# A change to a kernel

A Trainium2 kernel in raw Bass. Each change is traced through the code before it is run; then its result is given, and at the end why.

## The inputs

From the reference program:

~~~python
D_MODEL = 1024
BATCH = 1
SEQ = 256
DEPTH = 4
N_MIXERS = 3
HEAD_DIM = 64
N_HEADS = 12
MIX_WIDTH = N_HEADS * HEAD_DIM
N_MEM = 256
N_MEM_HEADS = 4
MEM_WIDTH = N_MEM_HEADS * HEAD_DIM
ROPE_DIM = HEAD_DIM // 4
ROPE_THETA = 500000.0
POS_OFFSET_RANGE = 8192
IDX_HEADS = 8
IDX_DIM = 64
TOPK_MAX = 256
QBLOCK_A = 64
DIL_PAIRS = ((128, 1), (512, 4), (2048, 16))
B_GROUP_HEADS = 4
B_V_DIM = MIX_WIDTH // B_GROUP_HEADS
MOBA_BLOCK = 256
MOBA_TOPK = 3
QBLOCK_C = 16
D_FF = -(-8 * D_MODEL // (3 * 256)) * 256
ALPHA = (2 * DEPTH) ** 0.25
BETA = (8 * DEPTH) ** -0.25
LN_EPS = 1e-5
WIDTH_A = 3 * MIX_WIDTH + IDX_HEADS * IDX_DIM + IDX_HEADS + IDX_DIM + MEM_WIDTH
WIDTH_BC = 3 * MIX_WIDTH + MEM_WIDTH
DEPTH_2 = 2
PLE_DIM = 256
DA_HEADS = 4
DA_V = 2 * HEAD_DIM
DA_QK = DA_HEADS * 2 * HEAD_DIM
DA_WIDTH = DA_HEADS * DA_V
MLA_HEADS = 8
MLA_NOPE = 64
MLA_ROPE = 32
MLA_V = 64
MLA_Q_RANK = 256
MLA_KV_RANK = 128
MLA_WIDTH = MLA_HEADS * MLA_V
SW_HEADS = 8
SW_KV_HEADS = 2
def setup_inputs(seed=0):
    out = dict(first_inputs(seed))
    for name, value in second_inputs(seed + 1).items():
        if name != "x":
            out[name + "_2"] = value
    return out
def setup_inputs(seed=0):
    import zlib
    import numpy as np
    out = dict(_drawn_inputs(seed))
    spreads = {}
    factors = {'mem_ln_g': 8.0,
     'idx_kn_g': 5.959,
     'idx_kn_b': 6.708,
     'mla_q_norm_2': 5.75,
     'mla_kv_norm_2': 2.772,
     'sw_sinks_2': 5.228}
    for name, (base, spread) in spreads.items():
        noise = np.random.default_rng([zlib.crc32(name.encode()), seed]).standard_normal(out[name].shape)
        drawn = base * np.exp(spread * noise) if base else spread * noise
        out[name] = __import__('jax').numpy.asarray(drawn.astype(out[name].dtype))
    for name, factor in factors.items():
        out[name] = (out[name] * factor).astype(out[name].dtype)
    return out
~~~

## The kernel

This version passes the check below. Parts that the changes do not touch are left out, as marked.

~~~python
import math
from contextlib import ExitStack
import numpy as np
import concourse.bass as bass
from concourse import mybir
F32 = mybir.dt.float32
F32R = mybir.dt.float32r
I32 = mybir.dt.int32
ALU = mybir.AluOpType
ACT = mybir.ActivationFunctionType
AX = mybir.AxisListType
P = 128
T = 2
N = T * P
D = 1024
DEPTH = 4
HD = 64
# ... lines 18 to 23 left out
ALPHA = (2 * DEPTH) ** 0.25
LN_EPS = 1e-5
RMS_EPS = 1e-6
DEPTH_2 = 2
# ... lines 28 to 30 left out
REL_BUCKETS = 32
NEG = -1e30
SENTINEL = -3e38
SCALE = HD ** -0.5
MLA_SCALE = MLA_K ** -0.5
CAUSAL = 384
FULL = 512
REL_ROW = 384
CHUNK = 512
# ... lines 40 to 43 left out
CROSS = 120
PROLOGUE = 14
BANKS = [[(0,), (2,)], [(1,), (3,)]]
# ... lines 47 to 57 left out
    half = REL_BUCKETS // 2
# ... lines 59 to 89 left out
def column_chunks(start, stop):
    return [(c, min(CHUNK, stop - c)) for c in range(start, stop, CHUNK)]
class Task:
    def __init__(self, eng, kind, it, cost, sem, after, prio, lat, room, inc):
        self.eng = eng
        self.kind = kind
        self.it = it
        self.cost = cost
        self.sem = sem
        self.after = [k for k in after if k is not None]
        self.prio = prio
        self.lat = lat
        self.room = room
        self.inc = inc
        self.seq = 0
        self.n = 0
        self.begin = None
        self.end = None
        self.left = 0
        self.at = 0.0
        self.then = []
        self.release = None
        self.slot = None
        self.held = []
class Batch:
    def __init__(self, moves, dst, split, fed, clear):
        self.moves = moves
        self.dst = dst
        self.split = split
        self.fed = fed
        self.clear = clear
        self.turn = None
        self.hi = None
        self.take = None
class Chunk:
    def __init__(self, acts, k_tiles, col, width, how, dst, eng, clear):
        self.acts = acts
        self.k_tiles = k_tiles
        self.col = col
        self.width = width
        self.how = how
        self.dst = dst
        self.eng = eng
        self.clear = clear
        self.units = []
        self.take = [None, None]
        self.gate = [None, None]
class Unit:
    def __init__(self, u, k0, nk, row, chunk, weight):
        self.u = u
        self.k0 = k0
        self.nk = nk
        self.row = row
        self.chunk = chunk
        self.weight = weight
        self.load = None
        self.split = None
        self.low = None
        self.mm = [None, None]
        self.fed = [None, None]
class Step:
    def __init__(self, q, k, v, out, width=CAUSAL, dv=HD, scale=SCALE, flavour="plain", mask=None,
                 heads_out=None, bias_row=0, block=1, layer=0, mask_at=None):
        self.q = q
        self.k = k
        self.v = v
        self.out = out
        self.width = width
        self.dv = dv
        self.scale = scale
        self.flavour = flavour
        self.mask = mask
        self.heads_out = heads_out
        self.bias_row = bias_row
        self.block = block
        self.layer = layer
        self.mask_at = mask_at
        self.maps = len(q)
        self.turns = 1 if flavour in ("dilated", "differential") else len(q)
        self.s = 0
        self.i = 0
        self.qk = []
        self.fed = []
        self.clear = []
        self.scores = None
        self.logits = None
        self.top = None
        self.probs = None
        self.combine = None
        self.normal = [None, None]
        self.turn = [None, None]
        self.take = [None, None]
        self.values = None
        self.out_hi = None
        self.outputs = None
        self.before = None
        self.before2 = None
class IndexGroup:
    def __init__(self, t, heads, src):
# ... lines 189 to 200 stand in the diff
        self.g = g
        self.b = b
        self.load = None
# ... lines 204 to 210 stand in the diff
        self.layer = layer
        self.src = src
        self.dst = dst
# ... lines 214 to 220 stand in the diff
    def __init__(self):
        self.tasks = []
        self.units = []
        self.gains = []
        self.steps = []
        self.fed = {"x": [[None] * 8 for _ in range(T)], "h": [[None] * (FF // P) for _ in range(T)],
                    "s": [[None] * 4 for _ in range(T)], "mixed": [[None] * 8 for _ in range(T)]}
        self.used = {"x": [None, None], "s": [None, None]}
        self.order = {}
        self.gain_slot = [0, 0]
    def task(self, eng, kind, it, cost, sem, after=(), prio=1, lat=0, room=None, inc=1):
        k = Task(eng, kind, it, cost, sem, after, prio, lat, room, inc)
        k.seq = len(self.tasks)
        self.tasks.append(k)
        return k
# ... lines 236 to 238 left out
        ready = {e: [] for e in clock}
# ... lines 240 to 302 left out
        slot = g.j % 2
# ... lines 304 to 306 left out
        g.load = self.task("SP", "gain", g, 1000 * (2 if name_b else 1), None, after=free, lat=6000)
        self.gains.append(g)
        return g
    def split_batch(self, moves, dst, fed, clear=()):
        b = Batch(moves, dst, True, fed, [c for c in clear if c is not None])
        b.turn = self.task("PE", "turn_in", b, 110 * len(moves), "t_ready", [*fed, *b.clear], prio=0,
                           room=("tps", [(0,), (1,)]))
        b.hi = self.task("ACT", "batch_hi", b, 590, "t_hi", [b.turn, *b.clear], prio=0)
        b.take = self.task("DVE", "take", b, 690, "t_taken", [b.hi], prio=0)
        b.turn.release = b.take
        return b
    def tile_batches(self, source, k0, nk, dst, d0, t, fed, clear=()):
        out = []
        for k in range(0, nk, 4):
            m = min(4, nk - k)
            b = self.split_batch([(source, t, (k0 + k + j) * P, P) for j in range(m)], (dst, d0 + k, m, P, t), fed, clear)
            for j in range(m):
                self.fed[dst][t][d0 + k + j] = b.take
            out.append(b)
        return out
    def head_batches(self, source, cols, width, dst, d0, fed, clear=()):
# ... lines 328 to 338 left out
    def open_chunk(self, weight, k_tiles, acts, spec, fed=((), ()), clear=((), ()), banks=None, hold=((), ()),
                   rows=None, gains=None):
        col, width, how, dst = spec
        eng = "ACT" if how in ("silu", "sigmoid") else "DVE"
        ch = Chunk(acts, k_tiles, col, width, how, dst, eng, [[c for c in clear[t] if c is not None] for t in range(T)])
        banks = banks or BANKS
        base = 2 if acts == "s2" else 0
        name = "s" if acts == "s2" else acts
        for k0 in range(0, k_tiles, UK):
# ... lines 348 to 356 left out
            for t in range(T):
# ... lines 358 to 370 left out
                u.mm[t] = self.task("PE", "products", (u, t), 3 * nk * pe_cost(width), "mm_done", after,
                                    prio=1 + t, room=room)
# ... lines 373 to 379 stand in the diff
            ch.gate[t] = fed[t][0] if fed[t] else None
            if name in ("x", "mixed"):
# ... lines 382 to 385 left out
    def attention(self, steps, qk, score_banks, clear=()):
        for i, s in enumerate(steps):
# ... lines 388 to 392 left out
            b1, b2 = s.before, s.before2
            wide = s.width * s.maps
            s.scores = self.task("PE", "scores", s, 450 * s.maps, "scores_ready", s.qk, prio=0,
                                 room=("acc", score_banks))
            after = [s.scores, s.mask_at]
            if b2 is not None:
                after += [b2.turn[b2.turns - 1], b2.combine]
            s.logits = self.task("DVE", "logits", s, 160 + 1.03 * wide, "logits_ready", after, prio=0)
            s.scores.release = s.logits
            s.top = self.task("DVE", "maxima", s, 320 + 1.03 * wide + (1400 if s.flavour == "sinks" else 0),
                              "max_ready", [s.logits], prio=0)
            s.probs = self.task("ACT", "exponentials", s, 580 * s.maps + 0.83 * wide, "probs_ready", [s.top], prio=0)
            cost = {"differential": 4500, "dilated": 1300, "sinks": 450}.get(s.flavour, 200)
# ... lines 406 to 433 left out
    def stage(self, cost, fn, fed, prio=1, **kw):
        return self.task("DVE", "stage", Stage(fn, fed, **kw), cost, "stage", fed, prio=prio)
def plan(w):
    p = Plan()
    def lin(weight, k_tiles, acts, specs, **kw):
# ... lines 439 to 458 stand in the diff
        mem_chunks += lin(w["w_mem_kv"][l], 8, "x", [(0, 512, "mem_kv", l)])
    for l in range(DEPTH):
# ... lines 461 to 470 left out
    rel.release = rel_rows
    rel_saved = p.task("ACT", "save_rel_rows", rel_rows, 500, "rel_rows_saved", [rel_rows], lat=25000, inc=16)
    lambdas = p.task("DVE", "table_lambda", trig, 1500, "lambda_done", [trig])
    last_values = None
    u_clear = [saved]
    for l in range(DEPTH):
        kind, j = l % 3, l // 3
        width = 3144 if kind == 0 else 2560
        qm = 2888 if kind == 0 else 2304
        win = (w["w_in_a"], w["w_in_b"], w["w_in_c"])[kind][j]
        src = ("U", width, 0)
# ... lines 482 to 484 left out
        def copy(cols, **kw):
            return lin(win, 8, "x", [(c, n, "copy", (src, c)) for c, n in cols], clear=[u_clear] * T, **kw)
        mask = None
        if kind == 0:
# ... lines 489 to 493 left out
            chunks = copy([(0, 512), (512, 512), (1024, 512)])
            groups = []
            for t in range(T):
                per_bank = 512 // (P * (t + 1))
                for h in range(0, IDXH, 2 * per_bank):
# ... lines 499 to 516 stand in the diff
            clear_qk = [groups[-1].turn]
        else:
            chunks = copy([(0, 512), (512, 512), (1024, 512)])
            rope = p.stage(10500, "rope_heads", [*takes(chunks), lambdas], src=src)
# ... lines 521 to 560 left out
        if kind == 1:
            out = lin(w["w_out"][l], 8, "mixed", spec[:1], banks=[[(3,)], [(0,), (1,), (2,)]], hold=[[], [scored]])
# ... lines 563 to 569 stand in the diff
        for i, (c, n) in enumerate(widths):
            silu = lin(w["w_gate_up"][l], 8, "x", [(c, n, "silu", ("G",))],
                       clear=[[up.take[t]] if up else [last_values] for t in range(T)])[0]
            up = lin(w["w_gate_up"][l], 8, "x", [(FF + c, n, "up", i)], fed=[[silu.take[t]] for t in range(T)],
                     clear=[[turned[t]] for t in range(T)])[0]
            for t in range(T):
                turned[t] = p.tile_batches("H", 0, n // P, "h", c // P, t, [up.take[t]])[-1].turn
# ... lines 577 to 592 stand in the diff
            for ci, (c, n) in enumerate(column_chunks(0, D)):
                out += lin(win, 8, "x", [(C_G + D * i + c, n, "sigmoid", ("tmp", D, c))],
                           clear=[[ch.take[t] for ch in clear[ci:ci + 1]] if clear else [h_turned[t]] for t in range(T)], **kw)
            return out
        def copy(src, at, cols, how="copy", clear=(), **kw):
            return lin(win, 8, "x", [(c, n, how, (src, at + c - cols[0][0])) for c, n in cols],
                       clear=[[*u_clear, *clear]] * T, **kw)
# ... lines 600 to 629 left out
        used = p.used["s"]
# ... lines 631 to 656 left out
        _, branch_b = branch(w["w_br_b_2"], qm, gates, False, [mixed_b])
# ... lines 658 to 671 left out
        _, branch_c = branch(w["w_br_c_2"], sw, gates, False, [mixed_c])
        for t in range(T):
            for half in range(2):
                p.tile_batches("Y", 4 * half, 4, "x", 4 * half, t, [branch_c[half].take[t]], [p.used["x"][t]])
        used = p.used["s"]
# ... lines 677 to 695 stand in the diff
    return p
def build(nc, a, out):
    p = plan(a)
    order = p.order
    rel_rows = nc.dram_tensor("rel_rows", [BIAS_HEADS, P, REL_ROW], F32, kind="Internal").ap()
    mem_kv = nc.dram_tensor("mem_kv", [DEPTH, P, T * 512], F32, kind="Internal").ap()
    with ExitStack() as ctx:
        def sb(name, shape, dt=F32):
            return ctx.enter_context(nc.sbuf_tensor(name, shape, dt))
        def sem(name):
            return ctx.enter_context(nc.semaphore(name))
# ... lines 707 to 712 left out
        ctx.enter_context(nc.sbuf_tensor("raw_or_lo", [P, RAW, UK, CHUNK], F32))
# ... lines 714 to 717 left out
        tmp = sb("tmp", [P, T * D])
        gain = sb("gain", [P, 2, 2, D])
        ident = sb("ident", [P, P])
        knorm = sb("knorm", [P, 2, 2, HD])
# ... lines 722 to 728 left out
        stats = sb("stats", [P, T, 2, 6])
        small = sb("small", [P, 10, 16])
# ... lines 731 to 735 left out
        with att:
            def sba(name, shape, dt=F32):
                return att.enter_context(nc.sbuf_tensor(name, shape, dt))
# ... lines 739 to 749 left out
        ctx.enter_context(nc.sbuf_tensor("attention_or_ffn", [P, 7488 + 4096 + 6 * CAUSAL + 1024], F32))
        first = ExitStack()
# ... lines 752 to 761 left out
        ctx.enter_context(nc.sbuf_tensor("first_or_second", [P, 4 * CAUSAL + 2 * CAUSAL + T * 512 + T * P], F32))
        sT_hi = ctx.enter_context(nc.sbuf_tensor("sT_hi", [P, 4, N], F32R))
        sT_lo = ctx.enter_context(nc.sbuf_tensor("sT_lo", [P, 4, N], F32R))
        acc = ctx.enter_context(nc.psum_tensor("acc", [P, 4, 512], F32))
        tps = ctx.enter_context(nc.psum_tensor("tps", [P, 2, 512], F32))
        ops = ctx.enter_context(nc.psum_tensor("ops", [P, 2, 512], F32))
        S = {n: sem(n) for n in (
            "ident_landed", "prologue_landed", "x_landed", "mem_landed", "lambda_terms", "lambda_exp", "lambda_done",
            "angles", "trig_done", "rel_ready", "rel_rows_made", "rel_rows_saved", "mem_kv_saved",
            "mem_kv_landed", "bias_landed", "ple_landed", "out_landed", "hi_ready", "lo_ready",
# ... lines 772 to 778 stand in the diff
        def rows(src):
            if src == "x":
                return x[:]
            if src == "tmp":
                return tmp[:].rearrange("p (t c) -> p t c", t=T)
            if src == "H":
                return H[:]
            if src == "Y":
                return gain[:, :, 1, :]
            if src == "KI":
                return KI[:].rearrange("p (t c) -> p t c", t=T)
            if src == "MKV":
                return MKV[:].rearrange("p (t c) -> p t c", t=T)
            name, cols, off = src
            buf = {"U": U, "tmp": tmp}[name]
            return buf[:, off:off + T * cols].rearrange("p (t c) -> p t c", t=T)
# ... lines 795 to 877 left out
        def _(pool):
# ... lines 879 to 884 left out
            def normalise(s, j):
                lg = step_logits(s)
                pool.wait_ge(S["combined"], s.combine.n)
# ... lines 888 to 898 left out
        def _(act):
            def split_unit(u):
                act.wait_ge(unit_landed[u.u % RAW], 16 * (u.u // RAW + 1))
                if u.u >= SPLIT:
                    act.wait_ge(S["mm_done"], p.units[u.u - SPLIT].mm[1].n)
                nc.scalar.copy(w_hi[:, u.u % SPLIT, 0:u.nk, 0:u.chunk.width],
                               raw[:, u.u % RAW, 0:u.nk, 0:u.chunk.width]).then_inc(S["hi_ready"], 1)
            def batch_hi(b):
                act.wait_ge(S["t_ready"], b.turn.n)
                for c in b.clear:
                    act.wait_ge(S["mm_done"], c.n)
# ... lines 910 to 915 stand in the diff
                if ch.how == "silu":
                    fn = ACT.Silu
                    if ch.dst[0] == "G":
                        dst = G[:, t, 0:ch.width]
                    else:
                        src, col = ch.dst
# ... lines 922 to 937 stand in the diff
                if s.flavour == "sinks":
                    nc.scalar.activation(sink_exp[:, slot, :], sink_exp[:, slot, :], ACT.Exp)
                for m in range(1 if s.flavour == "dilated" else s.maps):
                    for t in range(T):
                        part = lg[:, :, tile_cols(s, t)] if s.flavour == "dilated" else lg[:, m, tile_cols(s, t)]
# ... lines 943 to 946 left out
            def normalise(s, j):
                lg = step_logits(s)
                act.wait_ge(S["combined"], s.combine.n)
# ... lines 950 to 963 left out
            for k in order["ACT"]:
                if k.kind == "split":
                    split_unit(k.it)
                elif k.kind == "batch_hi":
                    batch_hi(k.it)
                elif k.kind == "evict":
# ... lines 970 to 975 stand in the diff
                    normalise(*k.it)
                elif k.kind == "output_hi":
# ... lines 978 to 982 left out
                elif k.kind == "table_sin":
                    act.wait_ge(S["lambda_terms"], 1)
                    nc.scalar.activation(small[:, 0, 4:8], small[:, 0, 0:4], ACT.Exp).then_inc(S["lambda_exp"], 1)
# ... lines 986 to 992 left out
                elif k.kind == "save_mem_kv":
                    l, ch = k.it
                    for t in range(T):
                        act.wait_ge(S["acc_taken_dve"], ch.take[t].n)
                    act.dma_start(mem_kv[l], U[:, 1024 * l:1024 * l + 1024]).then_inc(S["mem_kv_saved"], 16)
                elif k.kind == "load_mem_kv":
                    l, used = k.it
                    if used is None:
                        act.wait_ge(S["mem_kv_saved"], 16 * DEPTH)
# ... lines 1002 to 1144 left out
        def _(dve):
            v = nc.vector
            chain = [0]
            def link(ins):
                chain[0] += 1
                ins.then_inc(S["dve_chain"], 1)
                dve.wait_ge(S["dve_chain"], chain[0])
            def rsqrt(y, var, a1, a2):
# ... lines 1153 to 1173 stand in the diff
                    ins = v.bn_aggr(mean_var[:, 2 * i:2 * i + 2], stats[:, i, 0:-(-width // 512), :])
                link(ins)
# ... lines 1176 to 1220 stand in the diff
                cs = trig[:, 1, :, f0:f0 + half].unsqueeze(2).to_broadcast([P, T, n, half])
                sn = trig[:, 0, :, f0:f0 + half].unsqueeze(2).to_broadcast([P, T, n, half])
# ... lines 1223 to 1229 left out
            def table_angles():
# ... lines 1231 to 1234 left out
                v.tensor_reduce(small[:, 0, 0:4], pr.rearrange("p l f d -> p (l f) d"), AX.X,
                                ALU.add).then_inc(S["lambda_terms"], 1)
# ... lines 1237 to 1269 left out
            def gains(g):
                slot = g.j % 2
                dve.wait_ge(gain_landed[slot], g.need)
                return gain[:, slot, 0, :], gain[:, slot, 1, :]
            def take_batch(b):
# ... lines 1275 to 1279 left out
                else:
                    dve.wait_ge(S["t_ready"], b.turn.n)
# ... lines 1282 to 1285 left out
            def take_half(ch, t):
                ps = acc[:, ch.units[0].mm[t].slot[0], 0:ch.width]
                dve.wait_ge(S["mm_done"], ch.units[-1].mm[t].n)
                for c in ch.clear[t]:
                    dve.wait_ge(S[c.sem], c.n)
                if ch.how == "copy":
                    src, col = ch.dst
                    ins = v.tensor_copy(rows(src)[:, t, col:col + ch.width], ps)
                elif ch.how == "mem_kv":
                    l = ch.dst
# ... lines 1296 to 1305 stand in the diff
                elif ch.how in ("branch_first", "branch"):
                    dve.wait_ge(S["acc_taken_act"], ch.gate[t].n)
                    c = slice(ch.dst, ch.dst + ch.width)
                    y, gate = rows("Y")[:, t, c], rows("tmp")[:, t, c]
# ... lines 1310 to 1315 left out
            def index_add(gr):
                wi = rows(gr.src)[:, :, 2816:2816 + IDXH]
                w = P * (gr.t + 1)
# ... lines 1319 to 1326 stand in the diff
                        ins = v.scalar_tensor_tensor(out=dst, in0=relu, scalar=weight, in1=dst,
                                                     op0=ALU.mult, op1=ALU.add)
                    if h != gr.heads[-1]:
                        link(ins)
                ins.then_inc(S["index_added"], 1)
                dve.wait_ge(S["index_added"], gr.add.n)
            def top_k(rounds, done):
# ... lines 1334 to 1343 left out
                if rounds[1] < TOPK // 8:
                    v.memset(small[:, 7, 0:1], 0.0).then_inc(done, 1)
                    return
                link(v.tensor_scalar(selected[:], scores[:], SENTINEL, NEG, ALU.not_equal, ALU.mult))
                v.tensor_tensor(selected[:], selected[:], masks[:, 0, :], ALU.add).then_inc(done, 1)
            def do_stage(st):
                done = S["stage"]
                for f in st.fed:
# ... lines 1352 to 1370 stand in the diff
                    for i in range(T):
# ... lines 1372 to 1378 stand in the diff
                    rope(r[:, :, 2304:2816].rearrange("p t (n d) -> p t n d", d=HD), IDXH, 0, 8)
                    wi = r[:, :, 2816:2816 + IDXH]
                    v.tensor_scalar(wi, wi, (IDXH * HD) ** -0.5, None, ALU.mult).then_inc(done, 1)
                elif fn == "rope_heads":
                    rope(rows(st.src)[:, :, 0:2 * MIX].rearrange("p t (n d) -> p t n d", d=HD), 2 * HEADS, 0, 8)
# ... lines 1384 to 1404 stand in the diff
                    sq = L[:, 0:1024].rearrange("p (t c) -> p t c", t=T)
                    link(v.tensor_tensor(sq, o, o, ALU.mult))
# ... lines 1407 to 1415 left out
                    v.tensor_tensor(o, o, rows(st.src)[:, :, 1536:2048], ALU.mult).then_inc(done, 1)
                elif fn == "gate_mixed":
                    o = rows(st.src)[:, :, 0:512]
                    src, col = st.z
                    v.tensor_tensor(o, o, rows(src)[:, :, col:col + 512], ALU.mult).then_inc(done, 1)
                elif fn == "latent_norm":
# ... lines 1422 to 1429 stand in the diff
                    heads = rows(st.src).rearrange("p t (n d) -> p t n d", d=MLA_K)
                    rope(heads[:, :, :, HD:MLA_K], MLA_H, 8, 16)
                    v.memset(small[:, 7, 0:1], 0.0).then_inc(done, 1)
                elif fn == "latent_keys":
# ... lines 1434 to 1439 left out
                    ins.then_inc(done, 1)
                elif fn == "twice_keys":
# ... lines 1442 to 1445 left out
                    ins.then_inc(done, 1)
# ... lines 1447 to 1459 left out
            def logits(s):
                lg = step_logits(s)
                if s.mask_at is not None:
                    dve.wait_ge(S[s.mask_at.sem], s.mask_at.n)
                if s.before2 is not None:
                    dve.wait_ge(S["t_ready"], s.before2.turn[s.before2.turns - 1].n)
                dve.wait_ge(S["scores_ready"], s.scores.n)
                b0 = s.scores.slot[0]
                ps = acc[:, b0:b0 + s.maps, 0:s.width]
                if s.width == FULL:
                    ins = v.tensor_scalar(lg, ps, s.scale, None, ALU.mult)
                else:
# ... lines 1472 to 1585 left out
~~~

## The check

Each version is built for the chip and then run in the instruction-level simulator with its race detector on. The run must end, and the outputs must be finite and agree with the reference within bounds. A version can fail by a data race, a semaphore race, a deadlock, NaN or inf, wrong values, a read of memory that it has not written, or a refusal by the build. The simulator fills memory that was never written with NaN and refuses most reads of bytes that still belong to an earlier tile. The race detector takes semaphore waits and drains, with what follows from them, as order. Queue order serves between TensorE's matmuls and transposes, except in the row-tile case below; on another engine it does not order a compute instruction's write after an earlier compute instruction's read, whatever the distance. It also counts as data races, when nothing orders them, two engines on one PSUM bank and 32-partition quadrant, reads included; two matmuls from different row tiles of one tiling mode into one bank and quadrant; and two Pool instructions in which different Q7 cores both read or both write the same 16 partitions, the cores being counted from each operand's start partition. A wait on an engine's compute instruction covers its earlier compute instructions. Most reads of SBUF or PSUM bytes last written under another tensor's name are refused, padding included.

## Change 1, to the kernel above

~~~diff
--- before.py
+++ after.py
@@ -189,12 +189,10 @@
         self.t = t
         self.heads = heads
         self.src = src
-        self.at = 0
         self.qk = []
         self.turn = None
         self.relu = None
         self.add = None
-        self.before2 = None
 class Gain:
     def __init__(self, j, g, b):
         self.j = j
@@ -204,7 +202,8 @@
         self.need = 0
         self.rest = None
 class Stage:
-    def __init__(self, fn, fed, t=None, layer=None, src=None, dst=None, low=None, z=None, gain=None, part=None):
+    def __init__(self, fn, fed, t=None, layer=None, src=None, dst=None, low=None, z=None, gain=None, half=None,
+                 banks=None, keep=False):
         self.fn = fn
         self.fed = fed
         self.t = t
@@ -214,7 +213,9 @@
         self.low = low
         self.z = z
         self.gain = gain
-        self.part = part
+        self.half = half
+        self.banks = banks
+        self.keep = keep
 def pe_cost(width):
     return width / 2.4 + 14
 class Plan:
@@ -373,7 +374,7 @@
             self.units.append(u)
             ch.units.append(u)
         for t in range(T):
-            cost = {"residual": 1400, "branch": 1400}.get(how, 150 + width * (0.88 if eng == "ACT" else 1.05))
+            cost = {"residual": 1400, "stats": 700, "branch": 1400}.get(how, 150 + width * (0.88 if eng == "ACT" else 1.05))
             ch.take[t] = self.task(eng, "evict", (ch, t), cost, "acc_taken_act" if eng == "ACT" else "acc_taken_dve",
                                    [ch.units[-1].mm[t], *fed[t], *ch.clear[t]], prio=0)
             ch.units[0].mm[t].release = ch.take[t]
@@ -439,20 +440,29 @@
         return [p.open_chunk(weight, k_tiles, acts, spec, **kw) for spec in specs]
     def takes(chunks):
         return [ch.take[t] for ch in chunks for t in range(T)]
-    def norm_tiles(fn, rest, gain, fed, source, after_half=None, cost=(4000, 1600)):
-        rests, seconds = [], []
+    def norm_tiles(fn, gain, fed, source, chunks=None, keep=False, also=((), ()), scale=2400, apply=1600):
+        done = []
         for t in range(T):
-            one = p.stage(cost[0], fn, [gain.load, *fed[t]], prio=0, t=t, gain=gain)
-            two = p.stage(cost[1], rest, [one], prio=0, t=t, gain=gain)
-            rests.append(two)
-            if source is not None:
-                p.tile_batches(source, 0, 4, "x", 0, t, [one], [p.used["x"][t]])
-                p.tile_batches(source, 4, 4, "x", 4, t, [two], [p.used["x"][t]])
-        gain.rest = rests
-        return rests
+            banks = [ch.units[0].mm[t] for ch in chunks] if chunks else None
+            st = dict(t=t, gain=gain, banks=banks, keep=keep)
+            first = p.stage(scale, fn + "_scale", fed[t], prio=0, **st)
+            halves = []
+            for half in range(2):
+                one = p.stage(apply, fn, [gain.load, first, *also[t]], prio=0, half=half, **st)
+                halves.append(one)
+                if chunks and not keep:
+                    banks[half].release = one
+                if source is not None:
+                    p.tile_batches(source, 4 * half, 4, "x", 4 * half, t, [one], [p.used["x"][t]])
+            done.append(halves)
+        gain.rest = [halves[1] for halves in done]
+        return done
+    def keep_rows(chunks, done):
+        return [[p.task("ACT", "keep_x", (chunks[i].units[0].mm[t], t, i, done[t][i]), 600, "x_kept", [done[t][i]],
+                        prio=0) for i in range(2)] for t in range(T)]
     mem = p.task("SP", "mem", None, 3000, "mem_landed", lat=2500, inc=16)
     g = p.gain("mem_ln_g", "mem_ln_b", None)
-    norm_tiles("mem_norm", "norm_rest", g, [[mem]] * T, "tmp", cost=(5400, 1600))
+    norm_tiles("mem_norm", g, [[mem]] * T, "tmp", scale=3800)
     mem_chunks = []
     saved = None
     for l in range(DEPTH):
@@ -499,18 +509,15 @@
                     for half in range(2):
                         groups.append(IndexGroup(t, list(range(h + half, h + 2 * per_bank, 2)), src))
             for i, gr in enumerate(groups):
-                gr.before2 = groups[i - 2] if i >= 2 else None
                 gr.qk = qk
-                gr.at = i % 2
                 gr.turn = p.task("PE", "index", gr, 900, "index_ready", [b.take for b in qk], prio=0,
                                  room=("ops", [(0,), (1,)]))
-                gr.relu = p.task("ACT", "index_relu", gr, 600, "index_relu",
-                                 [gr.turn, gr.before2.add if gr.before2 else None], prio=0)
-                gr.turn.release = gr.relu
-                gr.add = p.task("DVE", "index_add", gr, 700 * len(gr.heads), "index_added",
-                                [gr.relu, groups[i - 1].add if i else None, ri], prio=1)
-            rope = p.stage(10500, "rope_heads", [*takes(chunks), lambdas, groups[-1].add], src=src)
-            best = p.stage(8000, "top_k", [groups[-1].add, rope, rel_saved], src=(0, 4))
+                gr.relu = p.task("ACT", "index_relu", gr, 600, "index_relu", [gr.turn], prio=0)
+                gr.add = p.task("DVE", "index_add", gr, 450 * len(gr.heads), "index_added",
+                                [gr.relu, groups[i - 1].add if i else None, ri], prio=0)
+                gr.turn.release = gr.add
+            rope = p.stage(10500, "rope_heads", [*takes(chunks), lambdas, ri], src=src)
+            best = p.stage(8000, "top_k", [groups[-1].add, rel_saved], src=(0, 4))
             mask = p.stage(9000, "top_k", [best], src=(4, 8))
             vq = copy([v_a, (2048, 256)])
             vq += copy([(qm, 256)], banks=[[(0,)], [(1,)]])
@@ -563,7 +570,7 @@
         else:
             out = lin(w["w_out"][l], 8, "mixed", spec[:1], banks=[[(0,)], [(1,)]])
         out += lin(w["w_out"][l], 8, "mixed", spec[1:], hold=[[scored]] * T, banks=ANY)
-        norm_tiles("layer_norm", "norm_rest", g, [[ch.take[t] for ch in out] for t in range(T)], "x")
+        norm_tiles("layer_norm", g, [[ch.take[t] for ch in out] for t in range(T)], "x", out)
         widths = column_chunks(0, FF)
         silu = up = None
         turned = [None, None]
@@ -577,16 +584,20 @@
         g = p.gain("ln2_g", "ln2_b", l)
         down = lin(w["w_down"][l], FF // P, "h", [(c, n, "residual", c) for c, n in column_chunks(0, D)])
         u_clear = [down[-1].units[-1].mm[1]]
-        rests = norm_tiles("layer_norm", "norm_rest", g, [[ch.take[t] for ch in down] for t in range(T)],
-                           "x" if l < DEPTH - 1 else None)
+        fed = [[ch.take[t] for ch in down] for t in range(T)]
+        if l < DEPTH - 1:
+            norm_tiles("layer_norm", g, fed, "x", down)
+        else:
+            ready = norm_tiles("layer_norm", g, fed, None, down, keep=True, apply=2300)
+            x_in_banks = down
     da, low, qm, kvm = ("U", 2048, 0), ("U", 928, 4096), ("U", 768, 0), ("U", 1024, 1536)
     sw, sw_z, sw_k = ("U", 768, 5952), ("U", 512, 1536), ("U", 256, 2560)
     ple_rows, ple_out = ("U", 256, 3072), ("U", D, 0)
-    ready = [[rests[t]] for t in range(T)]
     for l in range(DEPTH_2):
         win = w["w_in_2"][l]
         g = p.gain("norm_pre_2", None, l)
-        norm_tiles("rms_pre", "rms_pre_rest", g, ready, "tmp", cost=(5000, 800))
+        keeps = keep_rows(x_in_banks, ready)
+        norm_tiles("rms_pre", g, ready, "tmp", x_in_banks, also=keeps, apply=800)
         h_turned = [p.fed["x"][t][7] for t in range(T)]
         def gate(i, clear, **kw):
             out = []
@@ -677,19 +688,22 @@
         for t in range(T):
             p.tile_batches(ple_rows, 0, 2, "s", 0, t, [ple], used)
         g = p.gain("norm_post_2", None, l)
-        out = lin(w["w_out_2"][l], 8, "x", [(c, n, "copy", (("tmp", D, 0), c)) for c, n in column_chunks(0, D)])
+        out = lin(w["w_out_2"][l], 8, "x", [(c, n, "stats", c) for c, n in column_chunks(0, D)])
         proj = lin(w["w_ple_proj_2"][l], 2, "s", [(c, n, "copy", (ple_out, c)) for c, n in column_chunks(0, D)])
-        rests = norm_tiles("rms_post", "rms_post_rest", g, [[ch.take[t] for ch in out] for t in range(T)], "x",
-                           cost=(5500, 1500))
-        pg = lin(w["w_ple_gate_2"][l], 8, "x", [(c, n, "sigmoid", ("tmp", D, c)) for c, n in column_chunks(0, D)],
-                 clear=[[rests[t]] for t in range(T)])
-        adds = [[], []]
+        norm_tiles("rms_post", g, [[ch.take[t] for ch in out] for t in range(T)], "x", out, apply=1500)
+        pg = lin(w["w_ple_gate_2"][l], 8, "x", [(c, n, "sigmoid", ("bank",)) for c, n in column_chunks(0, D)])
+        last = l == DEPTH_2 - 1
+        ready = [[], []]
         for ci, (c, n) in enumerate(column_chunks(0, D)):
             for t in range(T):
-                adds[t].append(p.stage(1500, "ple_add", [pg[ci].take[t], proj[ci].take[t]], prio=0, t=t,
-                                       src=ple_out, dst=(c, n)))
-        u_clear = [adds[0][-1], adds[1][-1]]
-        ready = adds
+                bank = pg[ci].units[0].mm[t]
+                add = p.stage(1500 if last else 2200, "ple_add", [pg[ci].take[t], proj[ci].take[t]], prio=0, t=t,
+                              src=ple_out, dst=(c, n), half=ci, banks=[bank], keep=not last)
+                if last:
+                    bank.release = add
+                ready[t].append(add)
+        x_in_banks = pg
+        u_clear = [ready[0][-1], ready[1][-1]]
     for t in range(T):
         p.task("SP", "store", (t, ready[t]), 2000, None, ready[t])
     p.arrange()
@@ -772,7 +786,7 @@
             "mm_done", "acc_taken_dve", "acc_taken_act", "t_ready", "t_hi", "t_taken", "stage",
             "scores_ready", "logits_ready", "max_ready", "probs_ready", "combined", "pv_ready",
             "out_hi", "act_normal", "pool_normal",
-            "out_taken", "dve_chain", "index_ready", "index_relu", "index_added")}
+            "out_taken", "dve_chain", "index_ready", "index_relu", "index_added", "x_kept")}
         unit_landed = [sem(f"unit_landed{i}") for i in range(RAW)]
         gain_landed = [sem(f"gain_landed{i}") for i in range(2)]
         block = ctx.enter_context(nc.Block())
@@ -910,6 +924,7 @@
                 hi, _, _ = act_split(b.dst[0])
                 nc.scalar.copy(batch_dst(b, hi), batch_src(b)).then_inc(S["t_hi"], 1)
             def take_half(ch, t):
+                bank = ch.units[0].mm[t].slot[0]
                 act.wait_ge(S["mm_done"], ch.units[-1].mm[t].n)
                 for c in ch.clear[t]:
                     act.wait_ge(S[c.sem], c.n)
@@ -922,16 +937,19 @@
                         dst = rows(src)[:, t, col:col + ch.width]
                 else:
                     fn = ACT.Sigmoid
-                    _, _, col = ch.dst
-                    dst = rows("tmp")[:, t, col:col + ch.width]
-                bank = ch.units[0].mm[t].slot[0]
+                    if ch.dst[0] == "bank":
+                        dst = acc[:, bank, 0:ch.width]
+                    else:
+                        _, _, col = ch.dst
+                        dst = rows("tmp")[:, t, col:col + ch.width]
                 nc.scalar.activation(dst, acc[:, bank, 0:ch.width], fn).then_inc(S["acc_taken_act"], 1)
             def index_relu(gr):
                 act.wait_ge(S["index_ready"], gr.turn.n)
-                if gr.before2 is not None:
-                    act.wait_ge(S["index_added"], gr.before2.add.n)
-                nc.scalar.activation(L[:, 512 * gr.at:512 * gr.at + 512], ops[:, gr.turn.slot[0], :],
-                                     ACT.Relu).then_inc(S["index_relu"], 1)
+                bank = ops[:, gr.turn.slot[0], :]
+                nc.scalar.activation(bank, bank, ACT.Relu).then_inc(S["index_relu"], 1)
+            def keep_x(bank, t, i, done):
+                act.wait_ge(S["stage"], done.n)
+                nc.scalar.copy(x[:, t, CHUNK * i:CHUNK * i + CHUNK], acc[:, bank.slot[0], :]).then_inc(S["x_kept"], 1)
             def exponentials(s):
                 lg, slot = step_logits(s), s.s % 2
                 act.wait_ge(S["max_ready"], s.top.n)
@@ -970,6 +988,8 @@
                     take_half(*k.it)
                 elif k.kind == "index_relu":
                     index_relu(k.it)
+                elif k.kind == "keep_x":
+                    keep_x(*k.it)
                 elif k.kind == "exponentials":
                     exponentials(k.it)
                 elif k.kind == "normalise":
@@ -1153,21 +1173,27 @@
                 v.tensor_scalar(a2, var, -0.5, None, ALU.mult)
                 link(v.tensor_scalar(a1.bitcast(I32), var.bitcast(I32), 1, None, ALU.logical_shift_right))
                 link(v.tensor_scalar(y.bitcast(I32), a1.bitcast(I32), -1.0, float(0x5F3759DF), ALU.mult, ALU.add))
+                n = y.shape[1]
                 for _ in range(3):
-                    n = y.shape[1]
                     if n <= T:
                         for i in range(n):
                             one = slice(i, i + 1)
-                            ins = v.scalar_tensor_tensor(out=a1[:, one], in0=y[:, one], scalar=a2[:, one],
-                                                         in1=y[:, one], op0=ALU.mult, op1=ALU.mult)
+                            ins = v.tensor_scalar(a1[:, one], y[:, one], y[:, one], a2[:, one], ALU.mult, ALU.mult)
+                        link(ins)
+                        for i in range(n):
+                            one = slice(i, i + 1)
+                            ins = v.tensor_scalar(y[:, one], a1[:, one], 1.5, y[:, one], ALU.add, ALU.mult)
                         link(ins)
                     else:
                         link(v.tensor_tensor(a1, y, y, ALU.mult))
                         link(v.tensor_tensor(a1, a1, a2, ALU.mult))
-                    link(v.scalar_tensor_tensor(out=y, in0=a1, scalar=1.5, in1=y, op0=ALU.add, op1=ALU.mult))
+                        link(v.scalar_tensor_tensor(out=y, in0=a1, scalar=1.5, in1=y, op0=ALU.add, op1=ALU.mult))
             mean_var, rs = small[:, 1, 0:4], small[:, 2, 0:2]
+            HALF = (slice(0, D // 2), slice(D // 2, D))
             def own(t):
                 return slice(0, T) if t is None else slice(t, t + 1)
+            def halves(g, half):
+                return [one[:, HALF[half]] for one in gains(g)]
             def norm_scale(t, width, eps):
                 o = own(t)
                 for i in range(o.start, o.stop):
@@ -1176,45 +1202,46 @@
                 var = small[:, 3, o]
                 link(v.tensor_scalar(var, mean_var[:, 2 * o.start + 1:2 * o.stop:2], eps, None, ALU.add))
                 rsqrt(rs[:, o], var, small[:, 8, o], small[:, 9, o])
-            def norm_apply(t, src, dst, g, cols, done=None):
+            def norm_apply(t, src, dst, g, done=None, back=None):
                 gg, bb = g
                 o = own(t)
                 for i in range(o.start, o.stop):
-                    ins = v.scalar_tensor_tensor(out=src[:, i, cols], in0=src[:, i, cols],
-                                                 scalar=mean_var[:, 2 * i:2 * i + 1], in1=gg[:, cols],
+                    ins = v.scalar_tensor_tensor(out=src[i], in0=src[i], scalar=mean_var[:, 2 * i:2 * i + 1], in1=gg,
                                                  op0=ALU.subtract, op1=ALU.mult)
                 link(ins)
                 for i in range(o.start, o.stop):
-                    ins = v.scalar_tensor_tensor(out=dst[:, i, cols], in0=src[:, i, cols], scalar=rs[:, i:i + 1],
-                                                 in1=bb[:, cols], op0=ALU.mult, op1=ALU.add)
+                    ins = v.scalar_tensor_tensor(out=dst[i], in0=src[i], scalar=rs[:, i:i + 1], in1=bb,
+                                                 op0=ALU.mult, op1=ALU.add)
+                if back is not None:
+                    link(ins)
+                    ins = v.bn_stats(back, dst[t])
                 if done is not None:
                     ins.then_inc(done, 1)
                 else:
                     link(ins)
-            def rms_scale(t, src, width):
+            def rms_bank_scale(t):
+                o = own(t)
+                mean, var, ms = mean_var[:, 2 * t:2 * t + 1], mean_var[:, 2 * t + 1:2 * t + 2], small[:, 3, o]
+                link(v.bn_aggr(mean_var[:, 2 * t:2 * t + 2], stats[:, t, :, :]))
+                link(v.tensor_scalar(ms, mean, mean, var, ALU.mult, ALU.add))
+                link(v.tensor_scalar(ms, ms, RMS_EPS, None, ALU.add))
+                rsqrt(rs[:, o], ms, small[:, 8, o], small[:, 9, o])
+            def rms_scale(src, width):
                 ms = small[:, 1, 0:2]
-                o = own(t)
-                for i in range(o.start, o.stop):
+                for i in range(T):
                     ins = v.tensor_tensor_reduce(out=L[:, i * width:(i + 1) * width], in0=src[:, i, :],
                                                  in1=src[:, i, :], scale=1.0, scalar=0.0, op0=ALU.mult, op1=ALU.add,
                                                  accum_out=ms[:, i:i + 1])
                 link(ins)
-                link(v.tensor_scalar(small[:, 3, o], ms[:, o], 1.0 / width, RMS_EPS, ALU.mult, ALU.add))
-                rsqrt(rs[:, o], small[:, 3, o], small[:, 8, o], small[:, 9, o])
-            def rms_apply(t, src, dst, g, cols, done=None):
-                o = own(t)
-                for i in range(o.start, o.stop):
-                    ins = v.scalar_tensor_tensor(out=dst[:, i, cols], in0=src[:, i, cols], scalar=rs[:, i:i + 1],
-                                                 in1=g[:, cols], op0=ALU.mult, op1=ALU.mult)
-                if done is not None:
-                    ins.then_inc(done, 1)
-                else:
-                    link(ins)
-            HALF = (slice(0, D // 2), slice(D // 2, D))
-            def rms_post(t, cols, g, done):
-                z = rows("tmp")
-                rms_apply(t, z, z, g, cols)
-                v.tensor_tensor(x[:, t, cols], x[:, t, cols], z[:, t, cols], ALU.add).then_inc(done, 1)
+                link(v.tensor_scalar(small[:, 3, 0:2], ms, 1.0 / width, RMS_EPS, ALU.mult, ALU.add))
+                rsqrt(rs, small[:, 3, 0:2], small[:, 8, 0:2], small[:, 9, 0:2])
+            def rms_apply(src, g):
+                for i in range(T):
+                    ins = v.scalar_tensor_tensor(out=src[:, i], in0=src[:, i], scalar=rs[:, i:i + 1], in1=g,
+                                                 op0=ALU.mult, op1=ALU.mult)
+                link(ins)
+            def in_bank(st):
+                return acc[:, st.banks[-1 if len(st.banks) == 1 else st.half].slot[0], :]
             def rope(heads, n, f0, half, out=None):
                 x1, x2 = heads[:, :, :, 0:half], heads[:, :, :, half:2 * half]
                 size = T * n * half
@@ -1296,10 +1323,11 @@
                     ins = v.tensor_copy(rows(("U", 512, 1024 * l))[:, t, :], ps)
                 elif ch.how == "residual":
                     c = slice(ch.dst, ch.dst + ch.width)
-                    y = rows("tmp")
-                    link(v.scalar_tensor_tensor(out=y[:, t, c], in0=x[:, t, c], scalar=ALPHA, in1=ps,
+                    link(v.scalar_tensor_tensor(out=ps, in0=x[:, t, c], scalar=ALPHA, in1=ps,
                                                 op0=ALU.mult, op1=ALU.add))
-                    ins = v.bn_stats(stats[:, t, ch.dst // 512, :], y[:, t, c])
+                    ins = v.bn_stats(stats[:, t, ch.dst // 512, :], ps)
+                elif ch.how == "stats":
+                    ins = v.bn_stats(stats[:, t, ch.dst // 512, :], ps)
                 elif ch.how == "up":
                     dve.wait_ge(S["acc_taken_act"], ch.gate[t].n)
                     ins = v.tensor_tensor(H[:, t, 0:ch.width], G[:, t, 0:ch.width], ps, ALU.mult)
@@ -1319,8 +1347,7 @@
                 dst = scores[:, 0:P] if gr.t == 0 else scores[:, P:CAUSAL]
                 dve.wait_ge(S["index_relu"], gr.relu.n)
                 for i, h in enumerate(gr.heads):
-                    at = 512 * gr.at + w * i
-                    relu, weight = L[:, at:at + w], wi[:, gr.t, h:h + 1]
+                    relu, weight = ops[:, gr.turn.slot[0], w * i:w * i + w], wi[:, gr.t, h:h + 1]
                     if h == 0:
                         ins = v.tensor_scalar(dst, relu, weight, None, ALU.mult)
                     else:
@@ -1352,19 +1379,23 @@
                     if f.sem is not None:
                         dve.wait_ge(S[f.sem], f.n)
                 fn, t = st.fn, st.t
-                if fn == "mem_norm":
+                if fn == "mem_norm_scale":
                     m = rows("tmp")
                     for c in range(2):
-                        ins = v.bn_stats(stats[:, t, c, :], m[:, t, 512 * c:512 * c + 512])
+                        ins = v.bn_stats(stats[:, t, c, :], m[:, t, HALF[c]])
                     link(ins)
                     norm_scale(t, D, LN_EPS)
-                    norm_apply(t, m, m, gains(st.gain), HALF[0], done)
+                elif fn == "mem_norm":
+                    m = {t: rows("tmp")[:, t, HALF[st.half]]}
+                    norm_apply(t, m, m, halves(st.gain, st.half), done)
+                elif fn == "layer_norm_scale":
+                    norm_scale(t, D, LN_EPS)
                 elif fn == "layer_norm":
-                    norm_scale(t, D, LN_EPS)
-                    norm_apply(t, rows("tmp"), x[:], gains(st.gain), HALF[0], done)
-                elif fn == "norm_rest":
-                    dst = rows("tmp") if st.gain.j == 0 else x[:]
-                    norm_apply(t, rows("tmp"), dst, gains(st.gain), HALF[1], done)
+                    bank = {t: in_bank(st)}
+                    if st.keep:
+                        norm_apply(t, bank, bank, halves(st.gain, st.half), done, stats[:, t, st.half, :])
+                    else:
+                        norm_apply(t, bank, {t: x[:, t, HALF[st.half]]}, halves(st.gain, st.half), done)
                 elif fn == "rope_index":
                     r = rows(st.src)
                     ki = r[:, :, 2824:2888]
@@ -1372,7 +1403,8 @@
                         ins = v.bn_stats(stats[:, i, 0, :], ki[:, i, :])
                     link(ins)
                     norm_scale(None, HD, LN_EPS)
-                    norm_apply(None, ki, ki, (knorm[:, st.layer, 0, :], knorm[:, st.layer, 1, :]), slice(0, HD))
+                    ki2 = {i: ki[:, i, :] for i in range(T)}
+                    norm_apply(None, ki2, ki2, (knorm[:, st.layer, 0, :], knorm[:, st.layer, 1, :]))
                     rope(ki.unsqueeze(2), 1, 0, 8)
                     twice = rows("KI").rearrange("p t (m d) -> p t m d", m=2)
                     v.tensor_copy(twice, ki.unsqueeze(2).to_broadcast([P, T, 2, HD]))
@@ -1384,21 +1416,26 @@
                     v.memset(small[:, 7, 0:1], 0.0).then_inc(done, 1)
                 elif fn == "top_k":
                     top_k(st.src, done)
+                elif fn in ("rms_pre_scale", "rms_post_scale"):
+                    rms_bank_scale(t)
                 elif fn == "rms_pre":
-                    rms_scale(t, x[:], D)
-                    rms_apply(t, x[:], rows("tmp"), gains(st.gain)[0], HALF[0], done)
-                elif fn == "rms_pre_rest":
-                    rms_apply(t, x[:], rows("tmp"), gains(st.gain)[0], HALF[1], done)
+                    v.scalar_tensor_tensor(out=rows("tmp")[:, t, HALF[st.half]], in0=in_bank(st), scalar=rs[:, own(t)],
+                                           in1=halves(st.gain, st.half)[0], op0=ALU.mult, op1=ALU.mult
+                                           ).then_inc(done, 1)
                 elif fn == "rms_post":
-                    rms_scale(t, rows("tmp"), D)
-                    rms_post(t, HALF[0], gains(st.gain)[0], done)
-                elif fn == "rms_post_rest":
-                    rms_post(t, HALF[1], gains(st.gain)[0], done)
+                    z, c = in_bank(st), HALF[st.half]
+                    link(v.scalar_tensor_tensor(out=z, in0=z, scalar=rs[:, own(t)], in1=halves(st.gain, st.half)[0],
+                                                op0=ALU.mult, op1=ALU.mult))
+                    v.tensor_tensor(x[:, t, c], x[:, t, c], z, ALU.add).then_inc(done, 1)
                 elif fn == "ple_add":
                     c = slice(st.dst[0], st.dst[0] + st.dst[1])
-                    gate = rows("tmp")[:, t, c]
+                    gate = in_bank(st)
                     link(v.tensor_tensor(gate, gate, rows(st.src)[:, t, c], ALU.mult))
-                    v.tensor_tensor(x[:, t, c], x[:, t, c], gate, ALU.add).then_inc(done, 1)
+                    if st.keep:
+                        link(v.tensor_tensor(gate, gate, x[:, t, c], ALU.add))
+                        v.bn_stats(stats[:, t, st.half, :], gate).then_inc(done, 1)
+                    else:
+                        v.tensor_tensor(x[:, t, c], x[:, t, c], gate, ALU.add).then_inc(done, 1)
                 elif fn == "sub_norm":
                     o = rows(st.src)[:, :, 0:512]
                     lam_init = 0.8 - 0.6 * math.exp(-0.3 * st.layer)
@@ -1422,8 +1459,8 @@
                     r = rows(st.src)
                     for cols, g in ((slice(0, 256), qnorm), (slice(256, 384), kvnorm)):
                         part, width = r[:, :, cols], cols.stop - cols.start
-                        rms_scale(None, part, width)
-                        rms_apply(None, part, part, g[:, st.layer, :], slice(0, width))
+                        rms_scale(part, width)
+                        rms_apply(part, g[:, st.layer, :])
                     rope(r[:, :, 384:416].unsqueeze(2), 1, 8, 16)
                     v.memset(small[:, 7, 0:1], 0.0).then_inc(done, 1)
                 elif fn == "latent_rope_q":
~~~

### Trace

1. The hunks in order.
- `IndexGroup` loses `at` and `before2`. `Stage` gains `half`, `banks`, `keep` and loses `part`.
- `open_chunk` gets a cost for `stats`.
- `norm_tiles` becomes one `_scale` stage and two half stages per tile. It moves bank releases. `keep_rows` adds ACT tasks on `x_kept`.
- Index: relu in place in `ops`, released by `add`. `rope` and `top_k` dependencies change.
- `w_out`, `w_down`: the residual stays in `acc`, and x stays there at the end of phase one.
- Phase two: `rms_pre` reads banks, `out` only takes statistics, `pg` applies sigmoid in its bank, and `ple_add` may keep x there.
- ACT: `take_half`, `index_relu`, `keep_x`. DVE: `rsqrt`, `norm_apply`, `rms_bank_scale`, `residual`, `stats`, and the stage bodies.

2. Index group. For t=0, `per_bank` = 4, giving heads 0,2,4,6 and 1,3,5,7 at width 128. For t=1, `per_bank` = 2, giving 0,2 / 1,3 / 4,6 / 5,7 at width 256. Each group fills 512 columns, so the relu over a whole bank reads written data. ACT waits `index_ready`, DVE waits `index_relu`, and the bank's release is now `gr.add`. Does the DVE read collide with the next PE write? `gr.turn.release = gr.add` moves the release past the last read. The PE wait code is left out, but its releases already carry different semaphores (`logits_ready`, both `acc_taken_*`).

3. `L` in the index phase. ACT no longer writes it, so dropping `groups[-1].add` from `rope` loses no protection there. `rope_heads` now waits `ri`, whose final instruction follows the rope that uses scratch. `index_add` reads `wi` at columns 2816..2823, while rope works on 0..1535. Can rope now fall between the two `top_k` stages? The state that the printed part reads is `scores` and `selected`. The middle of `top_k` is left out, so a scratch overlap cannot be shown.

4. `rsqrt`, n=1. a1 = y·y·a2 with a2 = -0.5·var, then y = (a1+1.5)·y, which is the same Newton step. The scalars are fp32 `[P,1]` pointers, or an immediate with a pointer. The Trainium skill's VectorE page says two pointer scalars must share a dtype, and they do. With n=2 the two columns are independent and `link(ins)` follows each pair. The `else` branch keeps its own final update. Correct.

5. PSUM operands. The Trainium skill's PSUM page allows VectorE one PSUM tensor input. `residual`: x in SBUF, `ps` in PSUM. `norm_apply`: bank with `gg`, then bank with `bb`. `rms_post`: bank with gain, then x with bank. `ple_add`: gate with U, then gate with x. `index_add`: relu with `dst` in SBUF. Each has one, all fp32, written as 4-byte words.

6. Layer norm in banks, t=0. Both takes write `ps` (linked), then `stats[:, 0, 0/1, :]`. `layer_norm_scale` waits for both takes, then links `bn_aggr` and computes `rs[:, 0:1]`. Half 0 uses `banks[0]` and half 1 `banks[1]`. Writing x half 0 is safe because `fed[t]` holds both takes, so both residual reads of x are done. t=1 uses `mean_var[:, 2:4]` and `rs[:, 1:2]`, so interleaving does no damage.

7. Statistics across the split. Could another stage overwrite `mean_var` or `rs` between scale and apply? `rope_index` and `latent_norm` write both tiles, but they need chunks fed from the x tiles that these applies produce. Mem norm precedes layer 0 the same way, since mem uses the same transposed tiles. When the next writer comes, `bn_aggr` overwrites `mean_var` only after the apply's first instruction was linked. `rs` is overwritten only after several links, and those cover its last reader.

8. Keep at the last layer. The half writes the bank, `link(ins)`, then `bn_stats(back, dst[t])` carries the `stage` increment. `keep_x` waits exactly that count and copies 512 columns to x. Does DVE's `rms_pre` read the same bank meanwhile? Its dependencies are `[gain.load, first, *also[t]]`, where `also[t]` holds both keeps of the tile. `do_stage` waits `S[f.sem]` for each, here `x_kept`. `rms_pre_scale` does not wait for the keeps, but touches only `stats` and `small`. No collision. The later `rms_post` read of x on DVE follows that wait.

9. RMS from statistics. `ms` = mean·mean + var, plus `RMS_EPS`, equals the mean square plus epsilon. `stats[:, t]` was refilled by the keep stages, or by the `stats` takes for `rms_post`. Both are in `fed[t]`. The values agree.

10. `ple_add`. ACT applies sigmoid to the bank in place, and DVE waits `pg[ci].take[t]` and `proj[ci].take[t]`. When kept, bank = gate·ple + x, then statistics. `ready[t]` gets ci=0, then ci=1, matching `chunks[i]` in `keep_rows`. `in_bank` with one bank picks index -1, the right one. In the last layer it writes x as before, and the store waits `ready[t]`.

11. Releases. `open_chunk` first sets `ch.take[t]`. For `down` of the last layer and non-last `pg`, the next `norm_tiles` sets `banks[half].release = one`. For the last `pg`, `bank.release = add`. For `w_out`, other `down` and `out`, the norm half does. All are set before `p.arrange()`.

12. Can held banks deadlock? `down` uses t=0 banks 0 and 2, t=1 banks 1 and 3: exactly four, and nothing before `rms_pre` needs `acc`. `out` holds four, and of the chunks `rms_post` depends on `out` alone. The delicate case is `pg` holding 0 and 2 while `proj` still needs one for `ple_add`. `proj` has earlier tasks and units, and its `s` inputs come from the earlier `ple` task. `pg` needs x tiles made after `rms_post`. ACT's `split_unit` for unit u waits `p.units[u - SPLIT].mm[1]`, so weights for late `pg` units sit behind the `proj` products. `arrange` is left out; no cycle follows from the printed lines.

13. Gain slots. `gain.rest` lists only half 1. Half 0 has the same dependencies, the same priority and an earlier `seq`, so it should precede half 1 on DVE, and half 1's `stage` count then covers its gain read. The tie rule is in the unseen scheduler.

14. `tmp` now carries mem rows, `rms_pre` output and branch gates. The first branch's gates still clear on `h_turned[t]`. `rms_pre` of the second layer writes it after the branch takes, with many linked waits between. Dropping the clear on `pg` is sound, as it no longer writes `tmp`.

15. No printed line yields a fault. The riskiest new access is DVE's `rms_pre` on a bank that ACT's `keep_x` reads, and `also=keeps` closes it. Residual risk lies in the hidden scheduler (bank holding, half order) and the hidden `top_k` scratch. The forecast is a pass.

Verdict before the run: it passes the check (chance of passing: 80 in 100).

### Result

The version deadlocked.

~~~text
DeadlockException: Deadlock detected!
simulate(): machine quiescent with 44 timeline(s) still parked — deadlock:
  core 0 I-1346: parked on SemWait { wait: SyncWait { sync_type: semaphore, id: 117, ant_name: Some("hi_ready"), wait_mode: sem_ge_imm, wait_value: Some(5), wait_reg: None }, receive_overhead_ns: 35 }
  core 0 I-17952: parked on SemWait { wait: SyncWait { sync_type: semaphore, id: 125, ant_name: Some("stage"), wait_mode: sem_ge_imm, wait_value: Some(1), wait_reg: None }, receive_overhead_ns: 11 }
  core 0 I-2681: parked on SemWait { wait: SyncWait { sync_type: semaphore, id: 122, ant_name: Some("t_ready"), wait_mode: sem_ge_imm, wait_value: Some(1), wait_reg: None }, receive_overhead_ns: 8 }
[cut]
~~~

## Why change 1 failed

Another version passed the same check. Against the failing version:

~~~diff
--- before.py
+++ after.py
@@ -397,7 +397,7 @@
                                  room=("acc", score_banks))
             after = [s.scores, s.mask_at]
             if b2 is not None:
-                after += [b2.turn[b2.turns - 1], b2.combine]
+                after += [*b2.turn[:b2.turns], b2.combine]
             s.logits = self.task("DVE", "logits", s, 160 + 1.03 * wide, "logits_ready", after, prio=0)
             s.scores.release = s.logits
             s.top = self.task("DVE", "maxima", s, 320 + 1.03 * wide + (1400 if s.flavour == "sinks" else 0),
@@ -445,7 +445,7 @@
         for t in range(T):
             banks = [ch.units[0].mm[t] for ch in chunks] if chunks else None
             st = dict(t=t, gain=gain, banks=banks, keep=keep)
-            first = p.stage(scale, fn + "_scale", fed[t], prio=0, **st)
+            first = p.task("DVE", "stage", Stage(fn + "_scale", fed[t], **st), scale, None, fed[t], prio=0)
             halves = []
             for half in range(2):
                 one = p.stage(apply, fn, [gain.load, first, *also[t]], prio=0, half=half, **st)
@@ -1499,7 +1499,7 @@
                 if s.mask_at is not None:
                     dve.wait_ge(S[s.mask_at.sem], s.mask_at.n)
                 if s.before2 is not None:
-                    dve.wait_ge(S["t_ready"], s.before2.turn[s.before2.turns - 1].n)
+                    dve.wait_ge(S["t_ready"], max(k.n for k in s.before2.turn[:s.before2.turns]))
                 dve.wait_ge(S["scores_ready"], s.scores.n)
                 b0 = s.scores.slot[0]
                 ps = acc[:, b0:b0 + s.maps, 0:s.width]
~~~

The scale stages are counted on `stage` but never increment it. `first = p.stage(scale, fn + "_scale", fed[t], ...)` goes through the helper, which gives each task the semaphore `"stage"`. Each half stage lists `first` in its dependencies, and `do_stage` runs `dve.wait_ge(S[f.sem], f.n)` for it.

The body of `mem_norm_scale` is `bn_stats`, `link(ins)`, then `norm_scale(t, D, LN_EPS)`. That ends in `rsqrt`, whose instructions are closed by `link`, and `link` increments only `dve_chain`. `done` is used nowhere in it. `layer_norm_scale` and `rms_bank_scale(t)` omit it too.

The first `mem_norm` half therefore waits for `stage` >= 1 on the queue that had to supply it; I-17952 is likely that wait. No half is normalised, so no turn follows. The waits on `t_ready` >= 1 and `hi_ready` >= 5 are likely consequences.

Hunk 2 creates the task with semaphore `None`, so `if f.sem is not None` skips the wait and the task takes no count. This is a cure: the scale work precedes the half on the same queue, and `link` already waits for its completion. The rule comes from the code, and the message confirms it. A chip would hang too (not run): the Trainium skill's page on debugging hangs names unsatisfiable semaphore waits as a usual cause.

The trace in hindsight. Step 6 was true in what it said but stopped short. It said `layer_norm_scale` "links `bn_aggr` and computes `rs[:, 0:1]`" and moved on, without asking which instruction increments `stage`. Step 8 quoted the wait side ("`do_stage` waits `S[f.sem]` for each") but applied it only to `x_kept`, although `first` stands in the same list `[gain.load, first, *also[t]]`. Its claim that `keep_x` waits "exactly that count" also fails, since the counts include scale stages that never arrive. Step 9 checked the arithmetic of `rms_bank_scale` and the source of its statistics, but not its increment, and it has the same omission.

The printed code showed it. The removed body passed `done` to `norm_apply` in the same stage as `norm_scale`. The new `mem_norm_scale` branch ends at `norm_scale(t, D, LN_EPS)`, while the neighbouring `mem_norm` branch passes `done`. Step 12 looked for a deadlock only in held banks and found no cycle; a missing increment needs none. Step 15's statement that no printed line yields a fault is therefore false.

To carry over. When a counted stage is split in two, find for each new task the one instruction that increments the semaphore it was registered with. A chain increment such as `link` does not meet a wait on `stage`.
